# A change to a kernel

A Trainium2 kernel in Tile for eight cores. Each change is traced through the code before it is run; then its result is given, and at the end why.

## The inputs

From the reference program:

~~~python
D_MODEL = 1024
BATCH = 1
SEQ = 512
DEPTH = 1
RET_HEADS = 4
RET_DK = 64
RET_DV = 128
RET_CHUNK = 128
NSA_HEADS = 8
NSA_GROUPS = 2
NSA_HPG = NSA_HEADS // NSA_GROUPS
NSA_DH = 64
CMP_LEN = 32
CMP_STRIDE = 16
CMP_HIDDEN = 128
SLC_LEN = 64
SLC_TOPK = 16
WIN = 512
NSA_QB = 64
D_FF = ((8 * D_MODEL + 3 * 256 - 1) // (3 * 256)) * 256
ROPE_THETA = 10000.0
EPS = 1e-6
NEG = -1e30
FORCE = 1e6
IN_SIZES = (RET_HEADS * RET_DK, RET_HEADS * RET_DK, RET_HEADS * RET_DV, RET_HEADS * RET_DV,
            NSA_HEADS * NSA_DH,
            NSA_GROUPS * NSA_DH, NSA_GROUPS * NSA_DH,
            NSA_GROUPS * NSA_DH, NSA_GROUPS * NSA_DH,
            NSA_GROUPS * NSA_DH, NSA_GROUPS * NSA_DH,
            3 * NSA_HEADS)
IN_COLS = sum(IN_SIZES)
IN_SPLITS = tuple(int(v) for v in np.cumsum(IN_SIZES)[:-1])
MIX_WIDTH = RET_HEADS * RET_DV + NSA_HEADS * NSA_DH
kernel_name = 'hybrid_retention_nsa_block'
_drawn_inputs = setup_float32
def setup_float32(seed: int = 0) -> dict:
    key = jax.random.key(0)
    k = jax.random.split(key, 20)
    def nrm(kk, shape, s):
        return jax.random.normal(kk, shape, jnp.float32) * s
    L, D, DH = DEPTH, D_MODEL, NSA_DH
    return {
        'x': nrm(k[0], (BATCH, SEQ, D), 1.0),
        'c': nrm(k[1], (BATCH, D), 1.0),
        'ln_mix_g': 1.0 + nrm(k[2], (L, D), 0.02),
        'ln_ffn_g': 1.0 + nrm(k[3], (L, D), 0.02),
        'w_ada': nrm(k[4], (L, D, 6 * D), 0.5 * D ** -0.5),
        'b_ada': nrm(k[5], (L, 6 * D), 0.01),
        'w_in': nrm(k[6], (L, D, IN_COLS), D ** -0.5),
        'cmp_pe_k': nrm(k[7], (L, CMP_LEN, DH), 0.02),
        'cmp_w1_k': nrm(k[8], (L, CMP_LEN * DH, CMP_HIDDEN), (CMP_LEN * DH) ** -0.5),
        'cmp_w2_k': nrm(k[9], (L, CMP_HIDDEN, DH), CMP_HIDDEN ** -0.5),
        'cmp_pe_v': nrm(k[10], (L, CMP_LEN, DH), 0.02),
        'cmp_w1_v': nrm(k[11], (L, CMP_LEN * DH, CMP_HIDDEN), (CMP_LEN * DH) ** -0.5),
        'cmp_w2_v': nrm(k[12], (L, CMP_HIDDEN, DH), CMP_HIDDEN ** -0.5),
        'w_out': nrm(k[13], (L, MIX_WIDTH, D), MIX_WIDTH ** -0.5),
        'w_ff_gate': nrm(k[14], (L, D, D_FF), D ** -0.5),
        'w_ff_up': nrm(k[15], (L, D, D_FF), D ** -0.5),
        'w_ff_down': nrm(k[16], (L, D_FF, D), D_FF ** -0.5),
        'ln_final_g': 1.0 + nrm(k[17], (D,), 0.02),
    }
def setup_float32(seed=0):
    import zlib
    import numpy as np
    out = dict(_drawn_inputs(seed))
    spreads = {}
    factors = {'ln_mix_g': 8.0,
     'ln_ffn_g': 8.0,
     'b_ada': 5.059,
     'cmp_pe_k': 8.0,
     'cmp_w1_k': 4.308,
     'cmp_w2_k': 4.128,
     'cmp_pe_v': 51.091,
     'ln_final_g': 8.009}
    for name, (base, spread) in spreads.items():
        noise = np.random.default_rng([zlib.crc32(name.encode()), seed]).standard_normal(out[name].shape)
        drawn = base * np.exp(spread * noise) if base else spread * noise
        out[name] = jnp.asarray(drawn.astype(out[name].dtype))
    for name, factor in factors.items():
        out[name] = (out[name] * factor).astype(out[name].dtype)
    return out
def setup_inputs():
    return {k: jnp.asarray(v).astype(jnp.bfloat16) for k, v in setup_float32(0).items()}
~~~

## The kernel

This version passes the check below.

~~~python
import contextlib
import numpy as np
import ml_dtypes
from concourse import bass, mybir
from concourse.kernels.custom_comms.operand import DstId, remote_transfer
from concourse.libnrt import PhysicalAddress, get_dma_mask_from_physical, logical_to_physical_core_id
F32 = mybir.dt.float32
BF = mybir.dt.bfloat16
F16 = mybir.dt.float16
ACT = mybir.ActivationFunctionType
ALU = mybir.AluOpType
AX = mybir.AxisListType
G = [list(range(8))]
EPS = 1e-6
S, D, NT = 512, 1024, 4
NEG = -1e30
def input_shard_spec():
    allax = ("core_a", "core_b", "hbm")
    return {
        "x": (None, allax, None),
        "c": (None, allax),
        "w_ada": (None, allax, None),
        "w_ff_gate": (None, None, allax),
        "w_ff_up": (None, None, allax),
        "w_ff_down": (None, allax, None),
    }
def _quad_writes(lg, parity):
    first = lg - lg % 4
    src = logical_to_physical_core_id(lg, parity, trn_type="TRN2")
    taken, writes = 0, []
    for member in range(first, first + 4):
        dst = logical_to_physical_core_id(member, parity, trn_type="TRN2")
        free = get_dma_mask_from_physical(src, dst) & ~taken
        mask = sum(1 << e for e in [e for e in range(16) if free >> e & 1][:4])
        taken |= mask
        writes.append((PhysicalAddress.from_phys(dst), mask))
    return writes
def _root_write(lg, parity):
    src, dst = [logical_to_physical_core_id(c, parity, trn_type="TRN2") for c in (lg, lg - lg % 8)]
    return PhysicalAddress.from_phys(dst), get_dma_mask_from_physical(src, dst)
def _tables():
    bf = ml_dtypes.bfloat16
    inv = 10000.0 ** (-np.arange(32) / 32.0)
    d = np.arange(128) % 32
    ang = np.arange(S)[None, :] * inv[d][:, None]
    cang = (np.arange(32) * 16 + 31)[None, :] * inv[d][:, None]
    P = np.zeros((128, 128))
    for o in range(128):
        if o % 64 < 32:
            P[o + 32, o] = -1.0
        else:
            P[o - 32, o] = 1.0
    eye = np.eye(128)
    idup = np.zeros((128, 128))
    pdup = np.zeros((128, 128))
    for hlf in range(2):
        idup[0:64, 64 * hlf:64 * hlf + 64] = eye[0:64, 0:64]
        pdup[0:64, 64 * hlf:64 * hlf + 64] = P[0:64, 0:64]
    f16 = np.concatenate([eye, P, idup, pdup, np.cos(cang), np.sin(cang),
                          np.cos(ang), np.sin(ang)], 1).astype(np.float16)
    i = np.arange(128)
    mqk = np.where(i[None, :] <= i[:, None], 0.0, NEG)
    t = (np.arange(NT)[None, :] * 128 + i[:, None])
    ce = np.arange(32) * 16 + 31
    cm = np.where((ce[None, None, :] <= t[:, :, None]) & (np.arange(32) < 31), 0.0, NEG).reshape(128, 128)
    cmT = np.full((128, S), 0.0)
    cmT[:32] = np.where((ce[:, None] <= np.arange(S)[None, :]) & (np.arange(32) < 31)[:, None], 0.0, NEG)
    valid = (t >= 31).astype(np.float64)
    two = (i[:, None] % 64 == i[None, :] % 64).astype(np.float64)
    b16 = np.concatenate([eye, two, mqk, mqk.T, cm, cmT, valid], 1).astype(bf)
    lg = np.log(1.0 - 2.0 ** (-5.0 - np.arange(4)))
    dec = np.zeros((8, 128, 256), np.float16)
    for r in range(8):
        qt = (np.arange(8)[:, None] * 64 + 32 * (r % 2) + np.arange(32)[None, :]).reshape(-1)
        dd = qt[None, :] - i[:, None]
        dec[r] = np.where(dd >= 0, np.exp(lg[r // 2] * np.maximum(dd, 0)), 0.0)
    return f16, b16, dec
def kernel(tc, ins, outs):
    nc = tc.nc
    f16t, b16t, dect = _tables()
    cf = nc.inline_tensor(f16t, name="cf16")
    cb = nc.inline_tensor(b16t, name="cb16")
    cd = nc.inline_tensor(dect, name="cdec")
    rl = np.zeros((3, 128, 2), np.float32)
    rl[:, :, 1] = 1.0
    rl[1] = (1.0, 0.0)
    crole = nc.inline_tensor(rl, name="crole")
    mm = nc.tensor.matmul
    act, vec, pool, sync = nc.scalar, nc.vector, nc.gpsimd, nc.sync
    ts, tt, stt = vec.tensor_scalar, vec.tensor_tensor, vec.scalar_tensor_tensor
    with tc.tile_pool(name="sb", bufs=1) as sb, tc.tile_pool(name="wk", bufs=2) as wk, \
            tc.psum_pool(name="pso", bufs=1) as pso, tc.psum_pool(name="ps", bufs=7) as psp, contextlib.ExitStack() as stack, tc.manual_schedule():
        def ps(shape, dt=F32):
            return psp.tile(shape, dt, name="b", tag="b")
        def sbt(shape, dt, name):
            return sb.tile(shape, dt, name=name)
        dsts = {}
        for n, shape, dt in (("ev0", [128, 8, 16], F32), ("eHt0", [128, 8, 320], F16), ("eHt1", [128, 8, 192], F16), ("eD", [128, 4, S], F16),
                             ("eC", [128, 8, 64], F32), ("eR", [128, 8, 32], BF), ("eN", [128, 8, 64], BF), ("ev16", [128, 8, 32], F32), ("eS", [128, 8, 64], F32),
                             ("eH0", [128, 8, 128], BF), ("eH1", [128, 8, 384], BF),
                             ("eF0", [128, 8, 192], BF), ("eF1", [128, 8, 192], BF), ("eF2", [128, 8, 128], BF),
                             ("eO00", [64, 8, 256], BF), ("eO01", [64, 8, 256], BF), ("eO10", [64, 8, 256], BF), ("eO11", [64, 8, 256], BF)):
            dsts[n] = sbt(shape, dt, n)
        for n in ("eO00", "eO01", "eO10", "eO11"):
            pool.memset(dsts[n][:], 0.0)
        cc = stack.enter_context(tc.collective(replica_groups=G, shared_outs=[t[:] for t in dsts.values()], sems=len(dsts)))
        sem = dict(zip(dsts, cc.sems))
        def gather(n, src, pat="R p f -> S p R f", kind="repeat"):
            inc = cc.remote_dma_broadcast_einops(dsts[n][:], src, remote_sem=sem[n], **{kind: pat})
            cc.wait_inc(sem[n], inc, acquire=[dsts[n][:]])
        def quad_gather(n, src):
            dst = dsts[n]
            for arm in tc.SwitchCoreId([mybir.EngineType.Pool]):
                lg = arm.logical % 128
                cc.remote_dma_fused([
                    remote_transfer(dst_ids=[DstId(rid=pa.rid, pnc=pa.pnc)], dma_engine_mask=mask,
                                    remote_sem=sem[n].sem, src=src, dst=dst[:, lg % 4])
                    for pa, mask in _quad_writes(lg, arm.node_id_4 & 1)])
            cc.wait_inc(sem[n], 16, acquire=[dst[:]])
        def send_root(pieces):
            total = sum(bin(_root_write(lg, 0)[1]).count("1") for lg in range(8))
            for arm in tc.SwitchCoreId([mybir.EngineType.Pool]):
                lg = arm.logical % 128
                pa, mask = _root_write(lg, arm.node_id_4 & 1)
                for n, src in pieces:
                    cc.remote_dma_fused([remote_transfer(dst_ids=[DstId(rid=pa.rid, pnc=pa.pnc)], dma_engine_mask=mask,
                                                         remote_sem=sem[n].sem, src=src, dst=dsts[n][:, lg % 8])])
                if lg % 8 == 0:
                    for n, _ in pieces:
                        cc.wait_inc(sem[n], total, acquire=[dsts[n][:]])
        def bc(ap, n=64):
            return ap.unsqueeze(2).broadcast_to([128, ap.shape[1], n])
        wada = sbt([128, 6144], BF, "wada")
        cv = sbt([128, 1], BF, "cv")
        xo = sbt([64, D], BF, "xo")
        cfs = sbt([128, 576], F16, "cfs")
        cos = sbt([128, 1024], F16, "cos")
        vr = sbt([64, 128], BF, "vr")
        cbs = sbt([128, 1156], BF, "cbs")
        wadav = ins["w_ada"][0]
        act.dma_start(out=xo[:], in_=ins["x"][0])
        sync.dma_start(out=wada[:, 0:2048], in_=wadav[:, 0:2048])
        pid = sync.partition_id()
        vpid = vec.partition_id()
        act.dma_start(out=cv[:], in_=ins["c"][0].rearrange("(p o) -> p o", o=1))
        act.dma_start(out=cbs[:, 0:256], in_=cb[:, 0:256])
        act.dma_start(out=vr[0:48, :], in_=ins["b_ada"][0].rearrange("(k p) -> k p", p=128))
        act.dma_start(out=cfs[:], in_=cf[:, 0:576])
        act.dma_start(out=vr[48:56, :], in_=ins["ln_mix_g"][0].rearrange("(k p) -> k p", p=128))
        act.dma_start(out=vr[56:64, :], in_=ins["ln_ffn_g"][0].rearrange("(k p) -> k p", p=128))
        act.preload_act_table_set("natural_log_exp_and_others")
        gr, i4, i3, rh = pid // 4, pid % 4, (pid % 4) % 3, pid // 2
        vi4, vg4 = vpid % 4, (vpid // 4) * 4
        win = ins["w_in"][0].rearrange("(k p) c -> p k c", p=128)
        def lw(dst, off, n):
            sync.dma_start(out=dst, in_=win[:, :, bass.ds(off, n)])
        wD = sbt([128, 8, 128], BF, "wD")
        wA = sbt([128, 8, 128], BF, "wA")
        w1 = sbt([128, 8, 128], BF, "w1")
        pe = sbt([8, 128], BF, "pe")
        vf = sbt([8, 128], BF, "vf")
        role = sbt([128, 2], F32, "role")
        lw(wD[:, :, 0:64], gr * 64 + i3 * 128 + ((i3 + 1) // 2) * 128 + 2048, 64)
        lw(wD[:, :, 64:128], gr * 64 + i3 * 128 + ((i3 + 1) // 2) * 256 + 2176, 64)
        sync.dma_start(out=cos[:], in_=cf[:, 576:1600])
        sync.dma_start(out=role[:], in_=crole[bass.ds(i3, 1)].rearrange("o p c -> (o p) c"))
        lw(wA[:, :, 0:64], pid * 64 + 1536, 64)
        lw(wA[:, :, 64:128], rh * 64 + 256, 64)
        al, lo, hi = slice(0, 128), slice(0, 64), slice(64, 128)
        idf, Pf, idd, Pd = cfs[:, 0:128], cfs[:, 128:256], cfs[:, 256:384], cfs[:, 384:512]
        ccos, csin = cfs[:, 512:544], cfs[:, 544:576]
        idb, two, mqk, mkq = cbs[:, 0:128], cbs[:, 128:256], cbs[:, 256:384], cbs[:, 384:512]
        cmq, cmk, valid = cbs[:, 512:640], cbs[0:32, 640:1152], cbs[:, 1152:1156]
        ones = sbt([128, 128], BF, "ones")
        vec.memset(ones[:], 1.0)
        epsc = sbt([128, 1], F32, "epsc")
        vec.memset(epsc[:], EPS)
        vaug = sbt([128, NT, 2, 65], F16, "vaug")
        pool.memset(vaug[:], 1.0)
        kraw = sbt([64, 32], F16, "kraw")
        vc = sbt([32, 65], BF, "vc")
        pool.memset(kraw[:], 0.0)
        pool.memset(vc[:], 0.0)
        pool.memset(vc[:, 64:65], 1.0)
        def rstd(out, ms, n, part=128):
            act.activation(out, ms, ACT.Ln, scale=1.0 / n, bias=epsc[0:part])
            act.activation(out, out, ACT.Exp, scale=-0.5)
        pw = pso.tile([128, 8, 64], F32, name="pw", tag="o")
        wsrc = sbt([128, 512], BF, "wsrc")
        pool.memset(wsrc[:], 0.0)
        def warm(n, dst):
            for _ in range(n):
                mm(dst.rearrange("p k t -> p (k t)") if len(dst.shape) == 3 else dst, lhsT=wsrc[:, 0:128], rhs=wsrc[:], start=True, stop=True)
        cc_ = sbt([128, 1], F32, "cc_")
        ce = sbt([128, 1], F32, "ce")
        csl = sbt([128, 1], F16, "csl")
        ss2 = sbt([64, 2], F32, "ss2")
        rs = sbt([64, 1], F32, "rs")
        junk = sbt([64, D], BF, "junk")
        act.activation(junk[:, 0:512], xo[:, 0:512], ACT.Square, accum_out=ss2[:, 0:1])
        stt(out=junk[:, 512:1024], in0=xo[:, 512:1024], scalar=1.0, in1=xo[:, 512:1024], op0=ALU.mult, op1=ALU.mult, accum_out=ss2[:, 1:2])
        ts(out=cc_[:], in0=cv[:], scalar1=-40.0, scalar2=None, op0=ALU.max)
        tt(out=rs[:], in0=ss2[:, 0:1], in1=ss2[:, 1:2], op=ALU.add)
        act.activation(ce[:], cc_[:], ACT.Exp, scale=-1.0)
        rstd(rs[:], rs[:], D, 64)
        ts(out=ce[:], in0=ce[:], scalar1=1.0, scalar2=None, op0=ALU.add)
        vec.reciprocal(out=ce[:], in_=ce[:])
        tt(out=csl[:], in0=ce[:], in1=cc_[:], op=ALU.mult)
        md = sbt([128, 48], F32, "md")
        vT = sbt([128, 64], F32, "vT")
        bT8 = sbt([128, 48], F32, "bT8")
        def mod_part(lo_, hi_):
            n = hi_ - lo_
            mp = ps([128, n])
            for c in range(lo_, hi_):
                mm(mp[:, c - lo_:c - lo_ + 1], lhsT=wada[:, c * 128:c * 128 + 128], rhs=csl[:], start=True, stop=True)
            return mp
        def mod_send(mp, lo_, hi_):
            mo = sbt([128, hi_ - lo_], F32, f"mo{lo_}")
            tt(out=mo[:], in0=mp[:], in1=bT8[:, lo_:hi_], op=ALU.add)
            gather(f"ev{lo_}", mo[:])
        def mod_done(lo_, hi_):
            vec.tensor_reduce(out=md[:, lo_:hi_], in_=dsts[f"ev{lo_}"][:].rearrange("p r c -> p c r"), axis=AX.X, op=ALU.add)
        pv = ps([128, 64], BF)
        nc.tensor.transpose(pv[:], vr[:], idb[0:64, 0:64])
        act.activation(vT[:], pv[:], ACT.Copy)
        xn = sbt([64, D], F16, "xn")
        ts(out=xn[:], in0=xo[:], scalar1=rs[:], scalar2=None, op0=ALU.mult)
        mp1 = mod_part(0, 16)
        ts(out=bT8[:], in0=vT[:, 0:48], scalar1=0.125, scalar2=None, op0=ALU.mult)
        mod_send(mp1, 0, 16)
        pt = ps([128, 8, 64], F16)
        for k in range(8):
            nc.tensor.transpose(pt[:, k], xn[:, k * 128:k * 128 + 128], idf[0:64, 0:64])
        xnT = sbt([128, 8, 64], F16, "xnT")
        act.copy(xnT[:], pt[:])
        px = ps([128, 8, 64], BF)
        for k in range(8):
            nc.tensor.transpose(px[:, k], xo[:, k * 128:k * 128 + 128], idb[0:64, 0:64])
        xT = sbt([128, 8, 64], F32, "xT")
        act.copy(xT[:], px[:])
        ppid = nc.tensor.partition_id()
        warm(11, pw[:])
        mod_done(0, 16)
        a1 = sbt([128, 8], F32, "a1")
        stt(out=a1[:], in0=md[:, 8:16], scalar=1.0, in1=vT[:, 48:56], op0=ALU.add, op1=ALU.mult)
        hO = [sbt([128, 5, 64], F16, "hO0"), sbt([128, 3, 64], F16, "hO1")]
        for k in range(5):
            ts(out=hO[0][:, k], in0=xnT[:, k], scalar1=a1[:, k:k + 1], scalar2=md[:, k:k + 1], op0=ALU.mult, op1=ALU.add)
        for k in range(5, 8):
            act.activation(hO[1][:, k - 5], xnT[:, k], ACT.Identity, bias=md[:, k:k + 1], scale=a1[:, k:k + 1])
        eHt = [dsts["eHt0"], dsts["eHt1"]]
        for i in range(2):
            gather(f"eHt{i}", hO[i][:].rearrange("p k t -> p (k t)"))
        wB = sbt([128, 8, 64], BF, "wB")
        wV = sbt([128, 8, 152], BF, "wV")
        wR = sbt([128, 8, 128], BF, "wR")
        dec = sbt([128, 256], F16, "dec")
        w2 = sbt([128, 2, 64], BF, "w2")
        wo = sbt([128, 8, D], BF, "wo")
        vec.tensor_copy(out=wB[0:1, 0, 0:1], in_=hO[1][0:1, 2, 0:1])
        lw(wB[:, :, :], rh * 64, 64)
        lw(wV[:, :, 0:128], rh * 128 + 512, 128)
        sync.dma_start(out=wV[:, :, 128:152], in_=win[:, :, 2816:2840])
        lw(wR[:], rh * 128 + 1024, 128)
        sync.dma_start(out=dec[:], in_=cd[bass.ds(pid, 1)].rearrange("o p q -> (o p) q"))
        for i, n in enumerate(("k", "v")):
            sync.dma_start(out=w1[64 * i:64 * i + 64], in_=ins["cmp_w1_" + n][0][bass.ds(i4 * 512, 512)].rearrange("(l d) h -> d l h", d=64))
        for i, n in enumerate(("k", "v")):
            sync.dma_start(out=pe[:, 64 * i:64 * i + 64], in_=ins["cmp_pe_" + n][0][bass.ds(i4 * 8, 8)])
            sync.dma_start(out=w2[:, i], in_=ins["cmp_w2_" + n][0])
        sync.dma_start(out=cbs[:, 256:1156], in_=cb[:, 256:1156])
        sync.dma_start(out=vf[:], in_=ins["ln_final_g"].rearrange("(k p) -> k p", p=128))
        rot = sbt([128, 1024], F16, "rot")
        ts(out=rot[:, 0:512], in0=cos[:, 0:512], scalar1=role[:, 0:1], scalar2=role[:, 1:2], op0=ALU.mult, op1=ALU.add)
        ts(out=rot[:, 512:1024], in0=cos[:, 512:1024], scalar1=role[:, 0:1], scalar2=None, op0=ALU.mult)
        def hk(k):
            return eHt[k // 5][:, :, (k % 5) * 64:(k % 5) * 64 + 64]
        jh = vpid % 2
        pjh = ppid % 2
        def hkh(k):
            return eHt[k // 5][:, :, bass.ds(pjh * 32 + (k % 5) * 64, 32)]
        def proj(w, out, rhs, ks=range(8)):
            for k in ks:
                mm(out, lhsT=w[:, k, :], rhs=rhs(k), start=k == 0, stop=k == 7)
        def muls(p, sl, n, c, s, name):
            raw = sbt([128, n], F16, name + "r")
            t1 = sbt([128, n], F16, name + "1")
            t2 = sbt([128, n], F16, name + "2")
            act.copy(raw[sl], p)
            rv_ = raw[sl]
            t1v, t2v = t1[sl], t2[sl]
            if len(c.shape) == 3:
                rv_, t1v, t2v = [z.rearrange("p (r i) -> p r i", i=32) for z in (rv_, t1v, t2v)]
            tt(out=t1v, in0=rv_, in1=c, op=ALU.mult)
            tt(out=t2v, in0=rv_, in1=s, op=ALU.mult)
            return t1, t2
        vproj_ps = {}
        def vproj(q2):
            p = ps([128, 2, 152])
            vproj_ps[q2] = p
            for qq in range(2):
                q = 2 * q2 + qq
                for k in range(8):
                    for s_ in range(2):
                        mm(p[64 * s_:64 * s_ + 64, qq], lhsT=hk(k)[:, 2 * q + s_], rhs=wV[:, k], start=k == 0, stop=k == 7)
        def vevac(q2):
            p = vproj_ps[q2]
            vec.tensor_copy(out=rv[:, 2 * q2:2 * q2 + 2], in_=p[:, :, 0:128])
            gv = p[:, :, 128:152].rearrange("p q (b h) -> p q b h", b=3)[:, :, :, bass.ds(vpid, 1)].rearrange("p q b o -> p q (b o)")
            ts(out=den[:, 2 * q2:2 * q2 + 2], in0=gv, scalar1=-40.0, scalar2=None, op0=ALU.max)
        rv = sbt([128, NT, 128], BF, "rv")
        den = sbt([128, NT, 3], F32, "den")
        kR = sbt([128, S], F16, "kR")
        qR = sbt([128, 256], F16, "qR")
        qd = sbt([128, S], F16, "qd")
        mD = sbt([128, S], F16, "mD")
        eD = dsts["eD"]
        pD, pA = ps([128, S]), ps([128, S])
        proj(wD, pD[:], hk, range(5))
        proj(wA, pA[:], hk, range(5))
        proj(wD, pD[:], hk, range(5, 8))
        dr = sbt([128, S], F16, "dr")
        d1 = sbt([128, S], F16, "d1")
        d2 = sbt([128, S], F16, "d2")
        act.copy(dr[:], pD[:])
        tt(out=d1[:], in0=pD[:], in1=rot[:, 0:512], op=ALU.mult)
        tt(out=d2[:], in0=dr[:], in1=rot[:, 512:1024], op=ALU.mult)
        proj(wA, pA[:], hk, range(5, 8))
        pDr = ps([128, S])
        mm(pDr[:], lhsT=idf, rhs=d1[:], start=True, stop=False)
        mm(pDr[:], lhsT=Pf, rhs=d2[:], start=False, stop=True)
        pB = ps([128, 256])
        proj(wB, pB[lo].rearrange("p (r i) -> p r i", i=32), hkh)
        act.copy(mD[:], pDr[:])
        quad_gather("eD", mD[:])
        a1_, a2_ = muls(pA[:], al, S, cos[:, 0:512], cos[:, 512:1024], "ar")
        pool.tensor_copy(out=wada[0:1, 2048:2049], in_=mD[0:1, 0:1])
        sync.dma_start(out=wada[:, 2048:4096], in_=wadav[:, 2048:4096])
        w2r = sbt([128, 64], BF, "w2r")
        pool.tensor_scalar(out=w2r[:, 0:32], in0=w2[:, 0, 32:64], scalar1=-1.0, scalar2=None, op0=ALU.mult)
        pool.tensor_copy(out=w2r[:, 32:64], in_=w2[:, 0, 0:32])
        cv4 = cos[:].rearrange("p (c r i) -> p c r i", c=2, i=64)
        b1_, b2_ = muls(pB[lo], lo, 256, cv4[lo, 0, :, bass.ds(jh * 32, 32)], cv4[lo, 1, :, bass.ds(jh * 32, 32)], "br")
        vproj(0)
        vevac(0)
        pQ, pK, pq = ps([128, S]), ps([128, S]), ps([128, 256])
        mm(pQ[:], lhsT=idd[lo], rhs=a1_[lo], start=True, stop=False)
        mm(pK[:], lhsT=idf[hi], rhs=a1_[hi], start=True, stop=False)
        mm(pQ[:], lhsT=Pd[lo], rhs=a2_[lo], start=False, stop=True)
        mm(pK[:], lhsT=Pf[hi], rhs=a2_[hi], start=False, stop=True)
        mm(pq[:], lhsT=idd[lo], rhs=b1_[lo], start=True, stop=False)
        mm(pq[:], lhsT=Pd[lo], rhs=b2_[lo], start=False, stop=True)
        act.copy(kR[hi], pK[hi])
        act.activation(qR[hi], pq[hi], ACT.Copy, scale=0.125)
        act.activation(qd[:], pQ[:], ACT.Copy, scale=0.125)
        aT = sbt([128, 640], BF, "aT")
        off = [0, 256, 448, 576]
        rgc = sbt([128, 256], F32, "rgc")
        sgl = sbt([128, 256], F32, "sgl")
        ysq = sbt([128, 256], BF, "ysq")
        yg = sbt([128, 256], F32, "yg")
        yl = sbt([128, 256], F32, "yl")
        mR = sbt([128, 8, 32], BF, "mR")
        eR = dsts["eR"]
        cS = sbt([128, 32, 8], F16, "cS")
        pp = ps([128, 8], BF)
        nc.tensor.transpose(pp[:, 0:8], pe[:], idb[0:8, 0:8])
        vec.tensor_copy(out=cS[:, 31], in_=pp[:, 0:8])
        vproj(1)
        vevac(1)
        rs0, rs1 = ps([128, 448]), ps([128, 192])
        def rdst(kt):
            n = 256 - 64 * kt
            return rs0[:, off[kt]:off[kt] + n] if kt < 2 else rs1[:, off[kt] - 448:off[kt] - 448 + n]
        def decay(kt):
            n = 256 - 64 * kt
            tt(out=aT[:, off[kt]:off[kt] + n], in0=rdst(kt), in1=dec[:, 0:n], op=ALU.mult)
        for kt in range(NT):
            mm(rdst(kt), lhsT=kR[hi, kt * 128:kt * 128 + 128], rhs=qR[hi, kt * 64:256], start=True, stop=True)
        pR = pw[:, 0:4].rearrange("p k t -> p (k t)")
        prv = pR.rearrange("p (r i) -> p r i", i=32)
        proj(wR, prv, hkh, range(4))
        act.activation(den[:], den[:], ACT.Exp, scale=-1.0)
        CC = eD[:, 0].rearrange("p (m h l) -> p m h l", h=2, l=8)
        VV = eD[:, 2]
        KK = eD[:, 1]
        vec.tensor_copy(out=cS[:, 0:31], in_=CC[:, bass.ds(vi4 // 2, 31), bass.ds(vi4 % 2, 1)].rearrange("p m o l -> p m (o l)"))
        pc_ = [ps([128, 32]), ps([128, 32])]
        for l in range(8):
            for i in range(2):
                sl = slice(64 * i, 64 * i + 64)
                mm(pc_[i][:], lhsT=w1[sl, l], rhs=cS[sl, :, l], start=l == 0, stop=l == 7)
        hp = sbt([128, 2, 32], F32, "hp")
        for i in range(2):
            act.copy(hp[:, i], pc_[i][:])
        gather("eC", hp[:].rearrange("p i n -> p (i n)"))
        pool.tensor_copy(out=wada[0:1, 4096:4097], in_=hp[0:1, 0, 0:1])
        sync.dma_start(out=wada[:, 4096:6144], in_=wadav[:, 4096:6144])
        sync.dma_start(out=wo[:, 0:4], in_=ins["w_out"][0][0:512].rearrange("(h p) c -> p h c", p=128))
        sync.dma_start(out=wo[:, 4:8], in_=ins["w_out"][0][512:1024].rearrange("(h p) c -> p h c", p=128))
        wg = sbt([128, 8, 352], BF, "wg")
        wu = sbt([128, 8, 352], BF, "wu")
        wd = sbt([128, 3, D], BF, "wd")
        sync.dma_start(out=wg[:], in_=ins["w_ff_gate"][0].rearrange("(k p) c -> p k c", p=128))
        for kt in range(NT):
            decay(kt)
        nm = sbt([128, 3, NT], F32, "nm")
        dg = sbt([128, 3, S], BF, "dg")
        rows = {1: lo, 2: hi}
        qs_ = lambda q: slice(q * 128, q * 128 + 128)
        def diag(b, q, eng=None):
            if eng is vec:
                ts(out=dg[:, b, qs_(q)], in0=idb, scalar1=nm[:, b, q:q + 1], scalar2=None, op0=ALU.mult)
            else:
                act.activation(dg[:, b, qs_(q)], idb, ACT.Copy, scale=nm[:, b, q:q + 1])
        sc = {}
        def scores(qs):
            for b in (1, 2):
                sc[b, qs] = ps([128, 128 * sum(q + 1 for q in qs)])
            o = 0
            for q in qs:
                for b in (1, 2):
                    mm(sc[b, qs][:, o:o + 128 * q + 128], lhsT=qd[rows[b], qs_(q)], rhs=KK[rows[b], 0:128 * q + 128], start=o == 0, stop=False)
                o += 128 * q + 128
            for b in (1, 2):
                o = 0
                for q in qs:
                    o += 128 * q + 128
                    mm(sc[b, qs][:, o - 128:o], lhsT=idb, rhs=mqk, start=False, stop=q == qs[-1])
        def maxima(qs, bs=(1, 2), key=None, o=0):
            for q in qs:
                for b in bs:
                    vec.tensor_reduce(out=nm[:, b, q:q + 1], in_=sc[b, key or qs][:, o:o + 128 * q + 128], axis=AX.X, op=ALU.max, negate=True)
                o += 128 * q + 128
        def diags(qs, engs=(None, None)):
            for q in qs:
                for b in (1, 2):
                    diag(b, q, engs[b - 1])
        st, PT, pO = {}, {}, {}
        def scoresT(qs):
            for b in (1, 2):
                st[b, qs] = ps([128, 128 * sum(q + 1 for q in qs)])
            o = 0
            for q in qs:
                for kt in range(q + 1):
                    for b in (1, 2):
                        mm(st[b, qs][:, o:o + 128], lhsT=KK[rows[b], qs_(kt)], rhs=qd[rows[b], qs_(q)], start=o == 0, stop=False)
                    o += 128
            for b in (1, 2):
                o = 0
                for q in qs:
                    o += 128 * q + 128
                    mm(st[b, qs][:, o - 128:o], lhsT=idb, rhs=mkq, start=False, stop=False)
        def exps(b, qs):
            e = sbt([128, 128 * sum(q + 1 for q in qs)], BF, f"PT{b}{qs[0]}")
            act.activation(e[:], st[b, qs][:], ACT.Exp)
            PT[b, qs] = e
        def probs(qs, evac=True):
            for b in (1, 2):
                o = 0
                for q in qs:
                    n = q + 1
                    mm(st[b, qs][:, o:o + 128 * n].rearrange("p (k q) -> p k q", q=128), lhsT=ones[:],
                       rhs=dg[:, b, qs_(q)].unsqueeze(1).broadcast_to([128, n, 128]), start=False, stop=q == qs[-1])
                    o += 128 * n
                if evac:
                    exps(b, qs)
        def values(qs):
            o = 0
            for q in qs:
                for b in (1, 2):
                    for kt in range(q + 1):
                        mm(pO[q // 2][:, b, q % 2], lhsT=PT[b, qs][:, o + 128 * kt:o + 128 * kt + 128], rhs=vaug[:, kt, b - 1], start=kt == 0, stop=kt == q)
                o += 128 * q + 128
        Q3, Q2, Q1 = (3,), (2,), (0, 1)
        hs = sbt([128, 2, 32], F32, "hs")
        hx = sbt([128, 2, 31], F32, "hx")
        hl = sbt([128, 2, 31], F32, "hl")
        hid = sbt([128, 2, 31], F16, "hid")
        kc1 = sbt([64, 2, 32], F32, "kc1")
        kcT = sbt([64, 32], F16, "kcT")
        pool.memset(kcT[:], 0.0)
        scores(Q3)
        maxima(Q3)
        diags(Q3)
        scores(Q2)
        pvt = ps([128, NT, 128], F16)
        for q in range(NT):
            nc.tensor.transpose(pvt[:, q], VV[:, qs_(q)], idf)
        act.copy(vaug[:, :, :, 0:64], pvt[:].rearrange("p q (b d) -> p q b d", b=2))
        maxima(Q2, (1,))
        vec.tensor_reduce(out=hs[:].rearrange("p i n -> p (i n)"), in_=dsts["eC"][:, bass.ds(vg4, 4)].rearrange("p r c -> p c r"), axis=AX.X, op=ALU.add)
        for i in range(2):
            ts(out=hx[:, i], in0=hs[:, i, 0:31], scalar1=hs[:, i, 31:32], scalar2=-40.0, op0=ALU.add, op1=ALU.max)
        maxima(Q2, (2,))
        act.activation(hl[:], hx[:], ACT.Exp, scale=-1.0)
        act.activation(hl[:], hl[:], ACT.Ln, bias=1.0)
        act.activation(hl[:], hl[:], ACT.Exp, scale=-1.0)
        scoresT(Q3)
        proj(wR, prv, hkh, range(4, 8))
        ts(out=rgc[:], in0=pR, scalar1=-40.0, scalar2=None, op0=ALU.max)
        tt(out=hid[:], in0=hl[:], in1=hx[:], op=ALU.mult)
        diags(Q2, (vec, vec))
        probs(Q3)
        scores(Q1)
        pY = ps([128, 256])
        for kt in range(NT):
            n = 256 - 64 * kt
            mm(pY[:, kt * 64:256], lhsT=rv[:, kt], rhs=aT[:, off[kt]:off[kt] + n], start=kt == 0, stop=kt == NT - 1)
        act.activation(ysq[:], pY[:], ACT.Square)
        pk = ps([128, 3, 64])
        scoresT(Q2)
        mm(pk[0:64, 0, 0:31], lhsT=w2[:, 0], rhs=hid[:, 0], start=True, stop=True)
        mm(pk[0:64, 1, 0:31], lhsT=w2r[:], rhs=hid[:, 0], start=True, stop=True)
        mm(pk[0:31, 2], lhsT=hid[:, 1], rhs=w2[:, 1], start=True, stop=True)
        probs(Q2)
        maxima((0,), key=Q1)
        tt(out=kc1[:, :, 0:31], in0=pk[0:64, 0:2, 0:31], in1=cfs[lo, 512:576].rearrange("p (c n) -> p c n", c=2)[:, :, 0:31], op=ALU.mult)
        tt(out=kcT[:, 0:31], in0=kc1[:, 0, 0:31], in1=kc1[:, 1, 0:31], op=ALU.add)
        maxima((1,), key=Q1, o=128)
        diags(Q1, (None, vec))
        act.copy(vc[0:31, 0:64], pk[0:31, 2])
        pc = ps([128, NT, 32])
        pct = ps([32, S])
        scoresT(Q1)
        for q in range(NT):
            mm(pc[:, q], lhsT=qd[lo, qs_(q)], rhs=kcT[:], start=q == 0, stop=False)
        for q in range(NT):
            mm(pc[:, q], lhsT=idb, rhs=cmq[:, q * 32:q * 32 + 32], start=False, stop=q == 3)
        vec.tensor_reduce(out=nm[:, 0], in_=pc[:], axis=AX.X, op=ALU.max, negate=True)
        for q in range(4):
            diag(0, q, vec)
        mm(pct[:], lhsT=kcT[:], rhs=qd[lo, :], start=True, stop=False)
        mm(pct[:], lhsT=idb[0:32, 0:32], rhs=cmk, start=False, stop=False)
        act.activation(sgl[:], rgc[:], ACT.Exp, scale=-1.0)
        act.activation(sgl[:], sgl[:], ACT.Ln, bias=1.0)
        pool.tensor_scalar(out=sgl[:], in0=sgl[:], scalar1=2.0, scalar2=None, op0=ALU.mult)
        probs(Q1, evac=False)
        mm(pct[:], lhsT=ones[:, 0:32], rhs=dg[:, 0], start=False, stop=True)
        exps(1, Q1)
        pcx = sbt([32, S], BF, "pcx")
        act.activation(pcx[:], pct[:], ACT.Exp)
        exps(2, Q1)
        tt(out=yg[:], in0=rgc[:], in1=pY[:], op=ALU.mult)
        ts(out=den[:], in0=den[:], scalar1=1.0, scalar2=None, op0=ALU.add)
        vec.reciprocal(out=den[:], in_=den[:])
        tt(out=den[:, :, 0], in0=den[:, :, 0], in1=valid, op=ALU.mult)
        pN = ps([128, 256])
        mm(pN[:], lhsT=ones[:], rhs=ysq[:], start=True, stop=True)
        act.activation(yl[:], pN[:], ACT.Ln, scale=1.0 / 128, bias=epsc[:])
        pool.tensor_tensor(out=yl[:], in0=yl[:], in1=sgl[:], op=ALU.add)
        for h in (1, 0):
            pO[h] = ps([128, 3, 2, 65])
        values(Q3)
        values(Q2)
        values(Q1)
        lr = sbt([128, 3, NT], F32, "lr")
        yt = sbt([128, 3, NT, 64], BF, "yt")
        ynb = sbt([128, NT, 64], BF, "ynb")
        mN = sbt([128, 8, 64], BF, "mN")
        eN = dsts["eN"]
        dn = den[:].rearrange("p q b -> p b q")
        qq = {h: slice(2 * h, 2 * h + 2) for h in (0, 1)}
        for h in (1, 0):
            for q in (2 * h, 2 * h + 1):
                mm(pO[h][:, 0, q % 2], lhsT=pcx[:, qs_(q)], rhs=vc[:], start=True, stop=True)
        for h in (1, 0):
            vec.reciprocal(out=lr[:, :, qq[h]], in_=pO[h][:, :, :, 64])
        for h in (1, 0):
            tt(out=lr[:, :, qq[h]], in0=dn[:, :, qq[h]], in1=lr[:, :, qq[h]], op=ALU.mult)
        for h in (1, 0):
            tt(out=yt[:, :, qq[h]], in0=pO[h][:, :, :, 0:64], in1=lr[:, :, qq[h]].unsqueeze(3).broadcast_to([128, 3, 2, 64]), op=ALU.mult)
        for h in (1, 0):
            tt(out=yt[:, 0, qq[h]], in0=yt[:, 0, qq[h]], in1=yt[:, 1, qq[h]], op=ALU.add)
        for h in (1, 0):
            tt(out=ynb[:, qq[h]], in0=yt[:, 0, qq[h]], in1=yt[:, 2, qq[h]], op=ALU.add)
        act.activation(yl[:], yl[:], ACT.Exp, scale=-0.5)
        pool.tensor_tensor(out=mR[:].rearrange("p s i -> p (s i)"), in0=yg[:], in1=yl[:], op=ALU.mult)
        gather("eR", mR[:], "R p S f -> S p R f", "rearrange")
        mp2 = mod_part(16, 48)
        mo2 = sbt([128, 32], F32, "mo2")
        act.copy(mo2[:], mp2[:])
        pool.tensor_tensor(out=mo2[:], in0=mo2[:], in1=bT8[:, 16:48], op=ALU.add)
        gather("ev16", mo2[:])
        wbank = ps([128, 512])
        warm(4, wbank[:])
        for h in (1, 0):
            pynh = ps([128, 256], BF)
            for q in (0, 1):
                for s_ in range(2):
                    nc.tensor.transpose(pynh[64 * s_:64 * s_ + 64, qs_(q)], ynb[:, 2 * h + q], idb)
            if h:
                act.copy(mN[:, 4:8].rearrange("p s t -> p (s t)"), pynh[:])
            else:
                vec.tensor_copy(out=mN[:, 0:4].rearrange("p s t -> p (s t)"), in_=pynh[:])
        gather("eN", mN[:], "R p S f -> S p R f", "rearrange")
        for k in range(8):
            for h in range(4):
                mm(pw[:, k], lhsT=wo[:, h, k * 128:k * 128 + 128], rhs=eR[:, 2 * h:2 * h + 2], start=k == 0 and h == 0, stop=False)
        vec.tensor_copy(out=wu[0:1, 0, 0:1], in_=mN[0:1, 0, 0:1])
        sync.dma_start(out=wu[:], in_=ins["w_ff_up"][0].rearrange("(k p) c -> p k c", p=128))
        eNp = sbt([128, 4, 64], BF, "eNp")
        vec.tensor_copy(out=eNp[lo], in_=eN[lo, 0::2])
        vec.tensor_copy(out=eNp[hi], in_=eN[hi, 1::2])
        for k in range(8):
            ks = slice(k * 128, k * 128 + 128)
            for h in range(4):
                mm(pw[:, k], lhsT=wo[:, 4 + h, ks], rhs=eNp[:, h], start=False, stop=k == 7 and h == 3)
        mod_done(16, 48)
        ga1, sh2, sc2, ga2 = [md[:, 16 + 8 * i:24 + 8 * i] for i in range(4)]
        a2 = sbt([128, 8], F32, "a2")
        stt(out=a2[:], in0=sc2, scalar=1.0, in1=vT[:, 56:64], op0=ALU.add, op1=ALU.mult)
        sh2h = sbt([128, 8], F16, "sh2h")
        vec.tensor_copy(out=sh2h[:], in_=sh2)
        gaa = sbt([128, 8], F32, "gaa")
        tt(out=gaa[:], in0=ga1, in1=a2[:], op=ALU.mult)
        xa = sbt([128, 8, 64], F32, "xa")
        tt(out=xa[:], in0=xT[:], in1=bc(a2[:]), op=ALU.mult)
        u = sbt([128, 8, 64], F32, "u")
        h2 = sbt([128, 8, 64], BF, "h2")
        eH = [dsts["eH0"], dsts["eH1"]]
        for i, hh in enumerate((slice(0, 2), slice(2, 8))):
            tt(out=u[:, hh], in0=pw[:, hh], in1=bc(gaa[:, hh]), op=ALU.mult)
            tt(out=h2[:, hh], in0=u[:, hh], in1=xa[:, hh], op=ALU.add)
            gather(f"eH{i}", h2[:, hh].rearrange("p k t -> p (k t)"))
        x1 = sbt([128, 8, 64], F32, "x1")
        sqx = sbt([128, 8, 64], BF, "sqx")
        h0, h1 = slice(0, 4), slice(4, 8)
        for hh in (h0, h1):
            tt(out=x1[:, hh], in0=pw[:, hh], in1=bc(ga1[:, hh]), op=ALU.mult)
        for hh in (h0, h1):
            tt(out=x1[:, hh], in0=x1[:, hh], in1=xT[:, hh], op=ALU.add)
            act.activation(sqx[:, hh], x1[:, hh], ACT.Square)
        r1 = sbt([128, 64], F32, "r1")
        wbank = ps([128, 512])
        warm(6, wbank[:])
        pb = ps([128, 6])
        for f in range(3):
            m = 128 if f < 2 else 96
            for w_, j in ((wg, 0), (wu, 1)):
                for k in range(8):
                    mm(pb[0:m, 2 * f + j:2 * f + j + 1], lhsT=w_[:, k, f * 128:f * 128 + m], rhs=sh2h[:, k:k + 1], start=k == 0, stop=k == 7)
        fb = sbt([128, 6], F32, "fb")
        vec.tensor_copy(out=fb[:, 0:4], in_=pb[:, 0:4])
        vec.tensor_copy(out=fb[0:96, 4:6], in_=pb[0:96, 4:6])
        def h2k(k):
            e, k = (eH[0], k) if k < 2 else (eH[1], k - 2)
            return e[:, :, k * 64:k * 64 + 64]
        acts, pgu = [], []
        def fmm(f, ks):
            m = 128 if f < 2 else 96
            for w_, p in zip((wg, wu), pgu[f]):
                for k in ks:
                    mm(p[0:m], lhsT=w_[:, k, f * 128:f * 128 + m], rhs=h2k(k), start=k == 0, stop=k == 7)
        for f in range(3):
            pgu.append((ps([128, S]), ps([128, S])))
            fmm(f, range(0, 2))
        pss = ps([128, 64])
        for k in range(8):
            mm(pss[:], lhsT=ones[:], rhs=sqx[:, k], start=k == 0, stop=k == 7)
        rstd(r1[:], pss[:], D)
        gather("eS", r1[:])
        act.preload_act_table_set("silu_and_others")
        rall = dsts["eS"][:].rearrange("p r t -> p (r t)")
        pool.tensor_copy(out=wd[0:1, 0, 0:1], in_=r1[0:1, 0:1])
        sync.dma_start(out=wd[:, 0:2], in_=ins["w_ff_down"][0][0:256].rearrange("(k p) c -> p k c", p=128))
        sync.dma_start(out=wd[0:96, 2], in_=ins["w_ff_down"][0][256:352])
        gf = sbt([128, 8], F32, "gf")
        pg8 = ps([128, 8], BF)
        nc.tensor.transpose(pg8[:], vf[:], idb[0:8, 0:8])
        vec.tensor_copy(out=gf[:], in_=pg8[:])
        for f in range(3):
            m = 128 if f < 2 else 96
            pg, pu = pgu[f]
            fmm(f, range(2, 8))
            gs = wk.tile([128, S], F32, name="fgs")
            us = wk.tile([128, S], F32, name="fus")
            sl = wk.tile([128, S], F32, name="fsl")
            tt(out=gs[0:m], in0=pg[0:m], in1=rall[0:m], op=ALU.mult)
            act.activation(sl[0:m], gs[0:m], ACT.Silu, bias=fb[0:m, 2 * f:2 * f + 1])
            tt(out=us[0:m], in0=pu[0:m], in1=rall[0:m], op=ALU.mult)
            a = sbt([128, S], BF, f"act{f}")
            stt(out=a[0:m], in0=us[0:m], scalar=fb[0:m, 2 * f + 1:2 * f + 2], in1=sl[0:m], op0=ALU.add, op1=ALU.mult)
            acts.append(a)
        act.preload_act_table_set("natural_log_exp_and_others")
        x2 = sbt([128, 8, 64], F32, "x2")
        x2g = sbt([128, 8, 64], BF, "x2g")
        sq2 = sbt([128, 8, 64], BF, "sq2")
        pieces = ((0, 1, 2), (3, 4, 5), (6, 7))
        mF = [sbt([128, 8, len(ks), 64], BF, f"mF{i}") for i, ks in enumerate(pieces)]
        eF = [dsts[f"eF{i}"] for i in range(3)]
        pd = {}
        def down(k, fs):
            if k == 7:
                pd[k] = [ps([128, 256]), ps([128, 256])]
            elif k not in pd:
                pd[k] = ps([128, S])
            for f in fs:
                m = 128 if f < 2 else 96
                if k == 7:
                    for z in range(2):
                        mm(pd[k][z][:], lhsT=wd[0:m, f, k * 128:k * 128 + 128], rhs=acts[f][0:m, 256 * z:256 * z + 256], start=f == 0, stop=f == 2)
                    continue
                mm(pd[k][:], lhsT=wd[0:m, f, k * 128:k * 128 + 128], rhs=acts[f][0:m, :], start=f == 0, stop=f == 2)
        def scaled(i, j, k, eng, s0=0, s1=8):
            o, p = mF[i][:, s0:s1, j], (pd[k][s0 // 4] if k == 7 else pd[k])[:].rearrange("p (s t) -> p s t", t=64)
            if eng is act:
                act.activation(o, p, ACT.Copy, scale=ga2[:, k:k + 1])
            else:
                ts(out=o, in0=p, scalar1=ga2[:, k:k + 1], scalar2=None, op0=ALU.mult)
        for k in range(3):
            down(k, (0, 1))
        for i, ks in enumerate(pieces):
            for j, k in enumerate(ks):
                down(k, (2,) if i == 0 else range(3))
                if k == 7:
                    scaled(i, j, k, act, 0, 4)
                    scaled(i, j, k, vec, 4, 8)
                else:
                    scaled(i, j, k, (act, vec)[k % 2])
            gather(f"eF{i}", mF[i][:].rearrange("p s k t -> p s (k t)"), "R p S f -> S p R f", "rearrange")
        pt2 = [ps([128, 256], BF), ps([128, 256], BF)]
        p3 = ps([128, 1])
        for i, ks in enumerate(pieces):
            kk = slice(ks[0], ks[-1] + 1)
            pf = ps([128, len(ks), 64])
            for r in range(8):
                mm(pf[:].rearrange("p k t -> p (k t)"), lhsT=idb, rhs=eF[i][:, r], start=r == 0, stop=r == 7)
            tt(out=x2[:, kk], in0=pf[:], in1=x1[:, kk], op=ALU.add)
            act.activation(sq2[:, kk], x2[:, kk], ACT.Square)
            tt(out=x2g[:, kk], in0=x2[:, kk], in1=bc(gf[:, kk]), op=ALU.mult)
        def turned(ks):
            for k in ks:
                d0 = 64 * (k // 4)
                nc.tensor.transpose(pt2[(k % 4) // 2][d0:d0 + 64, (k % 2) * 128:(k % 2) * 128 + 128], x2g[:, k], idb)
        def sums(ks):
            for k in ks:
                for dh in range(2):
                    mm(p3[64 * dh:64 * dh + 64], lhsT=sq2[:, k], rhs=ones[:, 0:1], start=k == 0, stop=k == 7)
        turned(pieces[0])
        sums(range(6))
        turned(pieces[1])
        sums(pieces[2])
        turned(pieces[2])
        r2 = sbt([128, 1], F32, "r2")
        rstd(r2[:], p3[:], D)
        mO = sbt([128, 2, 256], BF, "mO")
        ts(out=mO[:, 0], in0=pt2[0][:], scalar1=r2[:], scalar2=None, op0=ALU.mult)
        act.activation(mO[:, 1], pt2[1][:], ACT.Copy, scale=r2[:])
        order = [(i, dh) for i in range(2) for dh in range(2)]
        send_root([(f"eO{i}{dh}", mO[64 * dh:64 * dh + 64, i]) for i, dh in order])
        ov = outs[0][0].rearrange("(r t) d -> t r d", t=64)
        for i, dh in order:
            (sync, act)[dh].dma_start(out=ov[:, :, dh * 512 + i * 256:dh * 512 + i * 256 + 256], in_=dsts[f"eO{i}{dh}"][:])
~~~

## The check

Each version is built for the chip and then run in the instruction-level simulator with its race detector on. The run must end, and the outputs must be finite and agree with the reference within bounds. A version can fail by a data race, a semaphore race, a deadlock, NaN or inf, wrong values, a read of memory that it has not written, or a refusal by the build. The simulator fills memory that was never written with NaN and refuses most reads of bytes that still belong to an earlier tile. Tile gives a tile its slot at its first write; tiles of one tag take their slots in the order in which the code first writes them, while other ready work may be reordered; a deadlock over slots is found when the kernel is built. The race detector takes semaphore waits and drains, with what follows from them, as order. Queue order serves between TensorE's matmuls and transposes, except in the row-tile case below; on another engine it does not order a compute instruction's write after an earlier compute instruction's read, whatever the distance. It also counts as data races, when nothing orders them, two engines on one PSUM bank and 32-partition quadrant, reads included; two matmuls from different row tiles of one tiling mode into one bank and quadrant; and two Pool instructions in which different Q7 cores both read or both write the same 16 partitions, the cores being counted from each operand's start partition. A wait on an engine's compute instruction covers its earlier compute instructions. Most reads of SBUF or PSUM bytes last written under another tensor's name are refused, padding included.

## Change 1, to the kernel above

~~~diff
--- before.py
+++ after.py
@@ -99,12 +99,12 @@
                              ("eC", [128, 8, 64], F32), ("eR", [128, 8, 32], BF), ("eN", [128, 8, 64], BF), ("ev16", [128, 8, 32], F32), ("eS", [128, 8, 64], F32),
                              ("eH0", [128, 8, 128], BF), ("eH1", [128, 8, 384], BF),
                              ("eF0", [128, 8, 192], BF), ("eF1", [128, 8, 192], BF), ("eF2", [128, 8, 128], BF),
-                             ("eO00", [64, 8, 256], BF), ("eO01", [64, 8, 256], BF), ("eO10", [64, 8, 256], BF), ("eO11", [64, 8, 256], BF)):
+                             ("eO0", [128, 8, 256], BF), ("eO1", [128, 8, 256], BF)):
             dsts[n] = sbt(shape, dt, n)
-        for n in ("eO00", "eO01", "eO10", "eO11"):
-            pool.memset(dsts[n][:], 0.0)
-        cc = stack.enter_context(tc.collective(replica_groups=G, shared_outs=[t[:] for t in dsts.values()], sems=len(dsts)))
-        sem = dict(zip(dsts, cc.sems))
+        vec.memset(dsts["eO0"][:], 0.0)
+        pool.memset(dsts["eO1"][:], 0.0)
+        cc = stack.enter_context(tc.collective(replica_groups=G, shared_outs=[t[:] for t in dsts.values()], sems=len(dsts) + 2))
+        sem = dict(zip([*dsts, "eO2", "eO3"], cc.sems))
         def gather(n, src, pat="R p f -> S p R f", kind="repeat"):
             inc = cc.remote_dma_broadcast_einops(dsts[n][:], src, remote_sem=sem[n], **{kind: pat})
             cc.wait_inc(sem[n], inc, acquire=[dsts[n][:]])
@@ -122,12 +122,12 @@
             for arm in tc.SwitchCoreId([mybir.EngineType.Pool]):
                 lg = arm.logical % 128
                 pa, mask = _root_write(lg, arm.node_id_4 & 1)
-                for n, src in pieces:
+                for n, dst, src in pieces:
                     cc.remote_dma_fused([remote_transfer(dst_ids=[DstId(rid=pa.rid, pnc=pa.pnc)], dma_engine_mask=mask,
-                                                         remote_sem=sem[n].sem, src=src, dst=dsts[n][:, lg % 8])])
+                                                         remote_sem=sem[n].sem, src=src, dst=dst[:, lg % 8])])
                 if lg % 8 == 0:
-                    for n, _ in pieces:
-                        cc.wait_inc(sem[n], total, acquire=[dsts[n][:]])
+                    for n, dst, _ in pieces:
+                        cc.wait_inc(sem[n], total, acquire=[dst])
         def bc(ap, n=64):
             return ap.unsqueeze(2).broadcast_to([128, ap.shape[1], n])
         wada = sbt([128, 6144], BF, "wada")
@@ -748,8 +748,8 @@
         mO = sbt([128, 2, 256], BF, "mO")
         ts(out=mO[:, 0], in0=pt2[0][:], scalar1=r2[:], scalar2=None, op0=ALU.mult)
         act.activation(mO[:, 1], pt2[1][:], ACT.Copy, scale=r2[:])
-        order = [(i, dh) for i in range(2) for dh in range(2)]
-        send_root([(f"eO{i}{dh}", mO[64 * dh:64 * dh + 64, i]) for i, dh in order])
+        order = [(i, dh, dsts[f"eO{i}"][64 * dh:64 * dh + 64]) for i in range(2) for dh in range(2)]
+        send_root([(f"eO{2 * i + dh}", dst, mO[64 * dh:64 * dh + 64, i]) for i, dh, dst in order])
         ov = outs[0][0].rearrange("(r t) d -> t r d", t=64)
-        for i, dh in order:
-            (sync, act)[dh].dma_start(out=ov[:, :, dh * 512 + i * 256:dh * 512 + i * 256 + 256], in_=dsts[f"eO{i}{dh}"][:])
+        for i, dh, dst in order:
+            (sync, act)[dh].dma_start(out=ov[:, :, dh * 512 + i * 256:dh * 512 + i * 256 + 256], in_=dst)
~~~

### Trace

1. The diff in order.
   - Hunk 1, destinations: `eO00`, `eO01`, `eO10`, `eO11` (each [64, 8, 256] BF) become `eO0`, `eO1` (each [128, 8, 256] BF). `vec.memset` clears `eO0`, and `pool.memset` clears `eO1`. The semaphore count becomes `len(dsts) + 2`, and the name map gains "eO2" and "eO3".
   - Hunk 2, `send_root`: pieces become triples (name, destination view, source). The remote write uses `dst[:, lg % 8]`, and the wait acquires `[dst]`.
   - Hunk 3, the tail: `order` carries a 64-partition view; names are `eO{2 * i + dh}`; the output DMAs read `dst`.

2. Semaphore count and names. The fixed entries are ev0, eHt0, eHt1, eD, eC, eR, eN, ev16, eS, eH0, eH1, eF0, eF1, eF2: 14. Formerly 14 + 4 = 18 tiles and 18 semaphores. Now 14 + 2 = 16 tiles and 16 + 2 = 18 semaphores. The zip list `[*dsts, "eO2", "eO3"]` has 18 names, so none is dropped. "eO0" to "eO3" are four distinct semaphores, two of which share a name with a tile.

3. Do two pieces share a semaphore, so that one wait could be met by the other's increments? With `f"eO{2 * i + dh}"`: (0,0) gives eO0, (0,1) gives eO1, (1,0) gives eO2, (1,1) gives eO3. Each sender issues one `remote_dma_fused` per name, so each semaphore at the root gets the sum of mask bits over eight senders. That is `total`, computed by a line that is unchanged. No other gather uses these names: the rest use ev, eH, eF and so on. One wait per semaphore, one set of increments: distinct.

4. Destination views by hand. For (0,0) `dst = dsts["eO0"][0:64]`, [64, 8, 256], and `dst[:, lg % 8]` is [64, 256]. The source `mO[0:64, 0]` is [64, 256]. For (0,1) the view is partitions 64 to 127 of eO0 and the source is `mO[64:128, 0]`. For (1,1) it is `eO1[64:128]` with `mO[64:128, 1]`. Shapes agree. Sender 0 writes columns 0 to 255 of the row, sender 3 writes 768 to 1023, and sender 7 writes 1792 to 2047. The sixteen blocks of one tile (two halves by eight senders) are disjoint, and no access steps partitions outside dim 0, which meets the Trainium skill's SBUF rule that partitions come from dim 0 alone.

5. Is slicing a view legal? `idd = cfs[:, 256:384]` is itself a view and is sliced as `idd[lo]` in a matmul, so views index again. In `send_root` the loop binds `dst` locally. In the tail the comprehension and the loop each unpack the triple from `order`, so the view in use belongs to its own (i, dh).

6. Do the results land in the right output columns? `turned` puts chunk k at partitions 64 * (k // 4), bank (k % 4) // 2, column half k % 2. So `mO[64dh:…, i]` holds chunks 4dh + 2i and 4dh + 2i + 1, that is columns dh*512 + i*256 onwards. The out slice is `dh * 512 + i * 256`, width 256. For (1,0), 512 to 767: chunks 4 and 5. The DMA's source [64, 8, 256] matches `ov` (t, r, d) at [64, 8, 256]. Values go where they did before.

7. Who writes the bytes first on non-root cores, where `wait_inc` sits under `if lg % 8 == 0`? There the out DMAs read eO0 and eO1 as cleared. `vec.memset(dsts["eO0"][:], 0.0)` covers all 128 partitions and 2048 elements, and `pool.memset` covers eO1 the same way. Every byte read is written, under its own tensor's name. The vector alias `vec` is bound above the pools, so the name exists here. Both writes are legal: VectorE and GpSimd write SBUF.

8. The memset of eO0 moved from Pool to Vector: can a remote write from another core overtake it? At the root, the Vector queue runs the memset, later `tt(out=mo[:], …)` in `mod_send`, whose result Pool sends as ev0. Pool must wait for that Vector instruction, and a wait on an engine's compute instruction covers its earlier compute instructions, the memset included. Another core reaches `send_root` only after its ev0 `wait_inc`, which needs the root's contribution. So every incoming eO write follows the root's memset by semaphore. This is the spot where the change could have introduced a race, and the ev0 exchange orders it.

9. Locally, does the out DMA see the Vector memset ordered? Tile records the memset as a writer of eO0, and the read of `dst` overlaps it. In addition, Pool's sends wait for `ts(out=mO[:, 0], …)` on Vector, far behind the memset. The eO1 memset is on Pool, ahead of everything there, and Tile generates the wait of the reading DMA.

10. At the root, two halves of one tile are now used at different times. Could the sync DMA reading `eO0[0:64]` collide with remote writes still arriving in `eO0[64:128]`? The partitions are disjoint, so no byte is shared. Each half is read after an acquire of exactly that half: `wait_inc(sem["eO0"], total, acquire=[eO0[0:64]])` and `wait_inc(sem["eO1"], …, acquire=[eO0[64:128]])`. A DMA semaphore's full count means that the data has landed, as the Trainium skill's DMA page says of completion increments. Were dependency tracking coarser than the half, it would add waits in Pool's program order and no cycle, since no Pool wait depends on the out DMAs.

11. Does an acquire of part of a shared output pass the builder? The printed lines do not include that code. Remote destinations are already parts of shared tensors, and the acquired region lies inside one listed in `shared_outs`. Nothing printed ties the number of semaphores to the number of tiles.

12. Space and Pool rules. Four tiles of 8 × 256 × 2 = 4096 B per partition become two, so SBUF use falls by 8 KiB, a fewer-partition tile having reserved its bytes on all partitions. Pool's one memset starts at partition 0, so each Q7 core writes its own 16 partitions, as with the Pool memsets of `vaug` after it. The Vector memset has no tensor input, so the two-quadrant input hazard has nothing to act on.

13. Weighing. The riskiest new access is the remote write into eO0 after a Vector memset, closed by Pool's wait for `mo` before the ev0 send. Next is the half-tile acquire, which the unprinted builder could only refuse; no printed line suggests it. Mapping, counts, shapes and coverage all agree. The forecast is a pass.

Verdict before the run: it passes the check (chance of passing: 90 in 100).

### Result

The version passed the check.

## Why change 1 passed

A near version read memory that it had not written, or went out of bounds:

~~~text
concourse.bass_interp.WorkerFailure: Worker process crashed during simulation: 2 (exit code 1), 3 (exit code 1), 4 (exit code 1), 5 (exit code 1), 6 (exit code 1), 7 (exit code 1), 8 (exit code 1)
Worker 2 raised RuntimeError: Attempt to read data for sbuf tensor eO00_122 (id: 20) accessed memory that's uninitialized
(The other workers' errors are in this exception's `raised`, and on stderr.)
~~~

From that version to this one:

~~~diff
--- before.py
+++ after.py
@@ -100,8 +100,10 @@
                              ("eH0", [128, 8, 128], BF), ("eH1", [128, 8, 384], BF),
                              ("eF0", [128, 8, 192], BF), ("eF1", [128, 8, 192], BF), ("eF2", [128, 8, 128], BF),
-                             ("eO00", [64, 8, 256], BF), ("eO01", [64, 8, 256], BF), ("eO10", [64, 8, 256], BF), ("eO11", [64, 8, 256], BF)):
+                             ("eO0", [128, 8, 256], BF), ("eO1", [128, 8, 256], BF)):
             dsts[n] = sbt(shape, dt, n)
-        cc = stack.enter_context(tc.collective(replica_groups=G, shared_outs=[t[:] for t in dsts.values()], sems=len(dsts)))
-        sem = dict(zip(dsts, cc.sems))
+        vec.memset(dsts["eO0"][:], 0.0)
+        pool.memset(dsts["eO1"][:], 0.0)
+        cc = stack.enter_context(tc.collective(replica_groups=G, shared_outs=[t[:] for t in dsts.values()], sems=len(dsts) + 2))
+        sem = dict(zip([*dsts, "eO2", "eO3"], cc.sems))
         def gather(n, src, pat="R p f -> S p R f", kind="repeat"):
             inc = cc.remote_dma_broadcast_einops(dsts[n][:], src, remote_sem=sem[n], **{kind: pat})
@@ -121,10 +123,10 @@
                 lg = arm.logical % 128
                 pa, mask = _root_write(lg, arm.node_id_4 & 1)
-                for n, src in pieces:
+                for n, dst, src in pieces:
                     cc.remote_dma_fused([remote_transfer(dst_ids=[DstId(rid=pa.rid, pnc=pa.pnc)], dma_engine_mask=mask,
-                                                         remote_sem=sem[n].sem, src=src, dst=dsts[n][:, lg % 8])])
+                                                         remote_sem=sem[n].sem, src=src, dst=dst[:, lg % 8])])
                 if lg % 8 == 0:
-                    for n, _ in pieces:
-                        cc.wait_inc(sem[n], total, acquire=[dsts[n][:]])
+                    for n, dst, _ in pieces:
+                        cc.wait_inc(sem[n], total, acquire=[dst])
         def bc(ap, n=64):
             return ap.unsqueeze(2).broadcast_to([128, ap.shape[1], n])
@@ -747,7 +749,7 @@
         ts(out=mO[:, 0], in0=pt2[0][:], scalar1=r2[:], scalar2=None, op0=ALU.mult)
         act.activation(mO[:, 1], pt2[1][:], ACT.Copy, scale=r2[:])
-        order = [(i, dh) for i in range(2) for dh in range(2)]
-        send_root([(f"eO{i}{dh}", mO[64 * dh:64 * dh + 64, i]) for i, dh in order])
+        order = [(i, dh, dsts[f"eO{i}"][64 * dh:64 * dh + 64]) for i in range(2) for dh in range(2)]
+        send_root([(f"eO{2 * i + dh}", dst, mO[64 * dh:64 * dh + 64, i]) for i, dh, dst in order])
         ov = outs[0][0].rearrange("(r t) d -> t r d", t=64)
-        for i, dh in order:
-            (sync, act)[dh].dma_start(out=ov[:, :, dh * 512 + i * 256:dh * 512 + i * 256 + 256], in_=dsts[f"eO{i}{dh}"][:])
+        for i, dh, dst in order:
+            (sync, act)[dh].dma_start(out=ov[:, :, dh * 512 + i * 256:dh * 512 + i * 256 + 256], in_=dst)
~~~

The riskiest read is the output DMA on the seven cores that receive nothing. `_root_write` aims every remote write of `send_root` at `lg - lg % 8`, and `if lg % 8 == 0` announces the counts in the root's arm alone. Yet all eight cores run `dma_start(... in_=dst)`.

A settled fact about eight cores matters here. `wait_inc`, as called here, only declares a gain. A dependent after the join waits for the largest count over the arms, and the join pads the others. A non-root core's DMA therefore does not hang, but no remote byte reaches its buffer.

`vec.memset(dsts["eO0"][:], 0.0)` and `pool.memset(dsts["eO1"][:], 0.0)` write all 128 partitions × 8 × 256 elements under the names read, so both halves of both tiles are defined. The base version had `pool.memset` on its four tiles.

The near version has neither memset, as the diff shows. Its message shows the effect: workers 2 to 8 fail, worker 2 on `eO00`. Worker 1 is not listed and is likely the root. The deciding rule, that never-written memory must as a rule not be read, comes from the check and the message.

The remaining reasons also hold: 18 distinct semaphores, disjoint half-tile rows and unchanged output columns.

On a chip. No chip run of this version is shown, and a pass in the simulator leaves that open.

The trace in hindsight. Step 7 decided it, naming the non-root reads and the two memsets. Step 8 has one false phrase: "Another core reaches `send_root` only after its ev0 `wait_inc`". That call executes nothing; `mod_done`'s `tensor_reduce`, which reads the acquired buffer, waits, and `mO` follows from it through data. The order claimed still holds. Step 8 argues only eO0's memset; eO1's is likewise covered, since the root's later Pool memset of `vaug` feeds `eN`. Step 6's example is wrong: in its (i, dh) order (1,0) is columns 256 to 511, chunks 2 and 3, while 512 to 767 with chunks 4 and 5 is (0,1); the general formula there is right. Step 10's "it would add waits in Pool's program order" is false too: `wait_inc`, as called here, holds no engine, so coarser tracking would make the reading DMAs on the sync and act queues wait, still without a cycle. Step 11 rests on unprinted builder code, as does step 13's "could only refuse"; the pass settles that a half-tile acquire builds and runs in the simulator.

To carry over. When a result is sent to one core but every core runs the store that reads the landing buffer, check that each other core writes all of that buffer, under its own name, before the store. When such tiles are merged, check that the clears still cover every partition.
